# A change to a kernel

A Trainium2 kernel in Tile. Each change is traced through the code before it is run; then its result is given, and at the end why.

## The inputs

From the reference program:

~~~python
D_MODEL = 1024
BATCH = 1
SEQ = 512
DEPTH = 2
GRID_W = 64
CTX_LEN = 256
N_Q_HEADS = 8
N_KV_HEADS = 2
HEAD_DIM = 64
ATTN_WIDTH = N_Q_HEADS * HEAD_DIM
KV_WIDTH = N_KV_HEADS * HEAD_DIM
Q_BLOCK = 128
ROPE_THETA = 10000.0
POOL_WINDOWS = (2, 4, 8, 16)
N_POOL_GROUPS = 4
POOL_GROUP_DIM = 128
POOL_WIDTH = N_POOL_GROUPS * POOL_GROUP_DIM
MIX_IN_WIDTH = ATTN_WIDTH + 2 * KV_WIDTH + POOL_WIDTH
MIX_OUT_WIDTH = ATTN_WIDTH + POOL_WIDTH
CONV_WIDTH = D_MODEL
CONV_K = 3
N_EXPERTS = 16
EXPERT_FF = 1024
CAPACITY_FACTOR = 2
NORM_EPS = 1e-6
DEEPNORM_ALPHA = (2 * DEPTH) ** 0.25
DEEPNORM_BETA = (8 * DEPTH) ** -0.25
kernel_name = 'hybrid_flow_trunk_gqa_pool_shortconv_ecmoe'
_drawn_inputs = setup_inputs
def setup_inputs(seed: int = 0) -> dict:
    key = jax.random.key(seed)
    ks = jax.random.split(key, 24)
    f32 = jnp.float32
    n_even = (DEPTH + 1) // 2
    n_odd = DEPTH // 2
    def dense(k, shape, fan_in, mult=1.0):
        return jax.random.normal(k, shape, f32) * (mult * fan_in ** -0.5)
    def gain(k, shape):
        return 1.0 + 0.02 * jax.random.normal(k, shape, f32)
    def small(k, shape):
        return 0.02 * jax.random.normal(k, shape, f32)
    return {
        'x': jax.random.normal(ks[0], (BATCH, SEQ, D_MODEL), f32),
        'c': jax.random.normal(ks[1], (BATCH, D_MODEL), f32),
        'ctx': jax.random.normal(ks[2], (BATCH, CTX_LEN, D_MODEL), f32),
        'c_ctx': jax.random.normal(ks[3], (D_MODEL,), f32),
        'w_mod': dense(ks[4], (DEPTH, D_MODEL, 6 * D_MODEL), D_MODEL, 0.5),
        'b_mod': 0.01 * jax.random.normal(ks[5], (DEPTH, 6 * D_MODEL), f32),
        'ln_mix_g': gain(ks[6], (DEPTH, D_MODEL)),
        'ln_mix_b': small(ks[7], (DEPTH, D_MODEL)),
        'ln_ffn_g': gain(ks[8], (DEPTH, D_MODEL)),
        'ln_ffn_b': small(ks[9], (DEPTH, D_MODEL)),
        'w_mix_in': dense(ks[10], (n_even, D_MODEL, MIX_IN_WIDTH), D_MODEL),
        'q_norm_g': gain(ks[11], (n_even, HEAD_DIM)),
        'k_norm_g': gain(ks[12], (n_even, HEAD_DIM)),
        'w_pool_grp': dense(ks[13], (n_even, N_POOL_GROUPS, POOL_GROUP_DIM, POOL_GROUP_DIM), POOL_GROUP_DIM),
        'pool_scale': gain(ks[14], (n_even, POOL_WIDTH)),
        'w_mix_out': dense(ks[15], (n_even, MIX_OUT_WIDTH, D_MODEL), MIX_OUT_WIDTH, DEEPNORM_BETA),
        'w_conv_in': dense(ks[16], (n_odd, D_MODEL, 3 * CONV_WIDTH), D_MODEL),
        'conv_w': dense(ks[17], (n_odd, CONV_K, CONV_WIDTH), CONV_K),
        'w_conv_out': dense(ks[18], (n_odd, CONV_WIDTH, D_MODEL), CONV_WIDTH, DEEPNORM_BETA),
        'w_router': dense(ks[19], (DEPTH, D_MODEL, N_EXPERTS), D_MODEL),
        'w_exp_gate': dense(ks[20], (DEPTH, N_EXPERTS, D_MODEL, EXPERT_FF), D_MODEL),
        'w_exp_up': dense(ks[21], (DEPTH, N_EXPERTS, D_MODEL, EXPERT_FF), D_MODEL),
        'w_exp_down': dense(ks[22], (DEPTH, N_EXPERTS, EXPERT_FF, D_MODEL), EXPERT_FF, DEEPNORM_BETA),
    }
def setup_inputs(seed=0):
    import zlib
    import numpy as np
    out = dict(_drawn_inputs(seed))
    spreads = {}
    factors = {'ctx': 8.0,
     'c_ctx': 7.531,
     'b_mod': 8.0,
     'q_norm_g': 8.0,
     'k_norm_g': 8.0,
     'pool_scale': 8.0}
    for name, (base, spread) in spreads.items():
        noise = np.random.default_rng([zlib.crc32(name.encode()), seed]).standard_normal(out[name].shape)
        drawn = base * np.exp(spread * noise) if base else spread * noise
        out[name] = __import__('jax').numpy.asarray(drawn.astype(out[name].dtype))
    for name, factor in factors.items():
        out[name] = (out[name] * factor).astype(out[name].dtype)
    return out
~~~

## The kernel

This version passes the check below. Parts that the changes do not touch are left out, as marked.

~~~python
from contextlib import ExitStack
import numpy as np
import concourse.bass as bass
import concourse.tile as tile
from concourse import mybir
F32 = mybir.dt.float32
F32R = mybir.dt.float32r
BF16 = mybir.dt.bfloat16
AF = mybir.ActivationFunctionType
ALU = mybir.AluOpType
AX = mybir.AxisListType
PSUM = bass.MemoryType.PSUM
P = 128
D = 1024
KO = D // P
S = 512
TT = S // P
C = 256
NH = 8
NKV = 2
HD = 64
KH = KO // 2
KEYS = S + C
KT = KEYS // P
NE = 16
CAP = 64
EPS = 1e-6
ALPHA = (2 * 2) ** 0.25
WIN = (2, 4, 8, 16)
NEG = -1.0
PAD = 8
PW = S + 2 * PAD
_C = {}
def _const_layout():
    off = 0
    for name, n in (("ident", P), ("tri", P), ("cos", TT * HD), ("sin", TT * HD), ("iota", CAP),
                    ("slot1", 1), ("selb", P), ("inv", 4 * 16)):
        _C[name] = (off, n)
        off += n
    return off
NCONST = _const_layout()
def _const_array():
    a = np.zeros((P, NCONST), np.float32)
    def put(name, v):
        o, n = _C[name]
        a[:, o:o + n] = np.asarray(v, np.float32).reshape(P, n)
# ... lines 47 to 69 left out
_V = {}
def _vec_layout():
    off = 0
    for name, n in (("cond", KO * 2), ("bcol", 2 * 6 * KO), ("lng", 3 * KO), ("lnb", 3 * KO),
                    ("pscale", 4), ("convw", 3 * KO), ("wr", 2 * KO * NE), ("sel2", 2)):
        _V[name] = (off, n)
        off += n
    return off
NVEC = _vec_layout()
def _cols(v):
    v = np.asarray(v)
    return np.moveaxis(v.reshape(v.shape[:-1] + (KO, P)), -1, 0)
def _pk(w):
    w = np.asarray(w)
    k, n = w.shape
    return np.ascontiguousarray(w.reshape(k // P, P, n).transpose(1, 0, 2))
def _side(w):
    return np.stack([_pk(v) for v in np.split(np.asarray(w), 2, 1)])
def _half(w):
    return np.ascontiguousarray(_pk(w).reshape(P, 2, KO // 2, -1).transpose(1, 0, 2, 3))
# ... lines 90 to 94 left out
    def put(name, v):
        a, n = _V[name]
        vec[:, a:a + n] = v.reshape(P, n)
# ... lines 98 to 133 left out
class Trunk:
    def __init__(self, nc, tc, ins, out, ctx):
        self.nc, self.tc, self.ins, self.out, self.ctx = nc, tc, ins, out, ctx
        self.n = 0
    def dump(self, name, ap):
        if getattr(self, "dbg", None) is None:
            return
        o = self.nc.dram_tensor("dbg_" + name, tuple(ap.shape), ap.dtype, kind="ExternalOutput").ap()
        self.nc.gpsimd.dma_start(o, ap)
        self.dbg[name] = 1
    def cv(self, name, rows=P):
        o, n = _C[name]
        return self.cst[:rows, o:o + n]
    def vv(self, name):
        o, n = _V[name]
        return self.vec[:, o:o + n]
    def block(self, b, dt=F32, n=4096):
        self.n += 1
        return self.base.tile([P, n], dt, tag=f"B{b}" if isinstance(b, int) else b, name=f"blk{b}_{self.n}")
    def load(self, b, src, n, parts=1):
        t = self.block(b)
        for i in range(parts):
            s = slice(i * n // parts, (i + 1) * n // parts)
            self.nc.sync.dma_start(t[:, s], src[:, s])
        return t
    def next_load(self, b):
        it = self.queue.pop(0) if self.queue else None
        if it:
            name, src, n = it
            self.w[name] = (self.load(b, src, n, 4 if f"_{NE - 1}_1" in name and name[0] == "d" else 1), b)
        else:
            self.freed.append(b)
    def rows(self):
        return self.base.tile([P, 512], F32, name="rows", tag="rows")
    def split(self, hi, lo, src, eng=None):
        nc = self.nc
        nc.scalar.copy(hi, src)
        (eng or nc.vector).tensor_tensor(lo, src, hi.bitcast(F32), ALU.subtract)
    def mm3(self, out, ah, al, bh, bl, start, stop):
        mm = self.nc.tensor.matmul
        mm(out, ah, bh, start=start, stop=False)
        mm(out, ah, bl, start=False, stop=False)
        mm(out, al, bh, start=False, stop=stop)
    def rsqrt(self, r, v, pool):
        nc = self.nc
        n = list(v.shape)
        t = pool.tile(n, F32, name="rs_t", tag="rs_t", bufs=2)
        nc.scalar.activation(t, v, AF.Ln)
        nc.scalar.activation(r, t, AF.Exp, scale=-0.5)
        self.newton(r, v, t)
    def newton(self, r, v, t):
        nc = self.nc
        if v.shape[1] == 1:
            nc.vector.scalar_tensor_tensor(t, r, v, r, ALU.mult, ALU.mult)
        else:
            nc.vector.tensor_tensor(t, r, r, ALU.mult)
            nc.vector.tensor_tensor(t, t, v, ALU.mult)
        nc.vector.tensor_scalar(t, t, -0.5, 1.5, ALU.mult, ALU.add)
        nc.vector.tensor_tensor(r, r, t, ALU.mult)
    def ln_row(self, i, pool, scale):
        nc = self.nc
        t = pool.tile([P, D], F32, name="gb", tag="gb", bufs=2)
        for h in range(2):
            p_b = self.bank(name="p_gb")
            for j in range(4):
                q = 8 * i + 4 * h + j
                nc.tensor.matmul(p_b[:, j * P:j * P + P], self.cv("ident")[0:64, q:q + 1].to_broadcast([64, P]),
                                 self.lnr, start=True, stop=True)
            nc.scalar.activation(t[:, h * 512:h * 512 + 512], p_b, AF.Copy, scale=scale)
        return t
    def residual(self, tt, gb):
        nc = self.nc
        a, n = self.A[:, tt, :], self.H[:, tt, :]
        nc.gpsimd.tensor_tensor(a, n, gb[0], ALU.mult)
        nc.gpsimd.tensor_tensor(a, a, gb[1], ALU.add)
    def bank(self, tag="sc", shape=(P, 512), name="p"):
        return self.ps.tile(list(shape), F32, tag=tag, name=f"{name}_{tag}", bufs=4 if tag == "sc" else 1)
    def mod_a(self, W, R, rows):
        nc = self.nc
        W = W.rearrange("p (k n) -> p k n", k=KO)
        for k in range(KO):
            c = 32 * (k % 4)
            nc.tensor.matmul(R[c:c + 32, :], self.condp[:, k, :], W[:, k], start=k < 4, stop=k >= 4)
        nc.scalar.copy(rows, R)
    def mod_cols(self, layer, g, j, rows, pc, dst, sel):
        nc = self.nc
        for b in range(4):
            nc.tensor.matmul(pc[:, 2 * b:2 * b + 2], rows[:, b * P:(b + 1) * P], sel,
                             start=True, stop=True)
        bias = self.vv("bcol").rearrange("p (l i k) -> p l i k", l=2, i=6)[:, layer, 3 * g:3 * g + 2, 2 * j:2 * j + 2]
        p4 = pc[:, 0:8].rearrange("p (t k s) -> p s t k", t=2, k=2)
        for s in range(dst.shape[1]):
            nc.vector.tensor_tensor(dst[:, s, :, 2 * j:2 * j + 2], p4[:, s], bias, ALU.add)
    def mod_item(self, layer, i, misc, dve=False, pool=None):
        nc = self.nc
        name = f"m{layer}_{i}"
        st = {}
        def first():
            W, b = self.w[name]
            st["rows"] = self.rows()
            self.mod_a(W, misc("mod_R"), st["rows"])
            self.next_load(b)
        def sums(k0, k1):
            W, b = self.w[name]
            W = W.rearrange("p (k n) -> p k n", k=KO)
            if k0 == 0:
                st["rows"] = self.rows() if pool is None else pool.tile([P, 512], F32, name="m_acc", bufs=2)
            a = st["rows"]
            for k in range(k0, k1):
                c = self.condp[:, k, 0:1]
                if pool is not None and k < KH:
                    t = pool.tile([P, 512], F32, name="m_tmp") if k else a
                    nc.gpsimd.tensor_tensor(t, W[:, k], c.to_broadcast([P, 512]), ALU.mult)
                    if k:
                        nc.gpsimd.tensor_tensor(a, a, t, ALU.add)
                elif k == 0:
                    nc.vector.tensor_scalar(a, W[:, k], c, None, ALU.mult)
                else:
                    nc.vector.scalar_tensor_tensor(a, W[:, k], c, a, ALU.mult, ALU.add)
            if k1 == KO:
                self.next_load(b)
        one = self.cv("tri")[:, P - 1:P]
        def second():
            rows = st["rows"]
            g, j = divmod(i, 6)
            if j < 4:
                m = self.mlat[:, g]
                self.mod_cols(layer, g, j, rows, misc("mod_pc"), m[:, None],
                              one.to_broadcast([P, 2]) if dve else self.vv("sel2"))
                if j == 3:
                    self.fold(self.FG if g else self.NG, m, 2 * layer if g else 1)
                return
            hf = j - 4
            p_b = misc("mod_b")
            sel = one.to_broadcast([P, P]) if dve else self.cv("selb")
            if g == 0:
                nc.tensor.matmul(p_b, sel, rows, start=True, stop=True)
                sl = self.m2b[:, hf * 512:(hf + 1) * 512]
                nc.vector.tensor_tensor(sl, p_b, sl, ALU.add)
            else:
                r = slice(64 * hf, 64 * hf + 64)
                nc.tensor.matmul(p_b[r, :], sel[:, 0:64], rows, start=True, stop=True)
                nc.vector.tensor_tensor(self.m5b[r, :], p_b[r, :], self.m5b[r, :], ALU.add)
        return (lambda: sums(0, 4), lambda: sums(4, KO), second) if dve else (first, second)
    def load_gates(self, layer, m2b, eng=None):
        nc = self.nc
        b = self.ins["bmod"][layer:layer + 1]
        self.m2b = m2b
        eng = eng or nc.gpsimd
        eng.dma_start(m2b, b[:, 2 * D:3 * D].broadcast_to([P, D]))
        for hf in range(2):
            o = 5 * D + hf * 512
            eng.dma_start(self.m5b[64 * hf:64 * hf + 64, :], b[:, o:o + 512].broadcast_to([64, 512]))
    def fold(self, GB, m, ln):
        nc = self.nc
        g = self.vv("lng")[:, ln * KO:(ln + 1) * KO]
        b = self.vv("lnb")[:, ln * KO:(ln + 1) * KO]
        nc.vector.tensor_scalar(m[:, 1], m[:, 1], 1.0, None, ALU.add)
        nc.vector.tensor_tensor(GB[:, 0], g, m[:, 1], ALU.mult)
        nc.vector.tensor_tensor(GB[:, 1], b, m[:, 1], ALU.mult)
        nc.vector.tensor_tensor(GB[:, 1], GB[:, 1], m[:, 0], ALU.add)
    def run(self):
        nc, tc, ctx, ins = self.nc, self.tc, self.ctx, self.ins
        self.base = base = ctx.enter_context(tc.tile_pool(name="base", bufs=1))
        self.cst = base.tile([P, NCONST], F32, name="cst")
        self.vec = base.tile([P, NVEC], F32, name="vec")
        nc.sync.dma_start(self.vec, ins["vec"])
        self.condp = base.tile([P, KO, 32], F32, name="condp")
        self.identb = base.tile([NE, NE], BF16, name="identb")
        self.mlat = base.tile([P, 2, 2, KO], F32, name="mlat")
        self.FG = base.tile([P, 2, KO], F32, name="FG")
        self.NG = base.tile([P, 2, KO], F32, name="NG")
        self.m5b = base.tile([P, 512], F32, name="m5b")
        self.slotT = base.tile([P, TT, NE], F32, name="slotT")
        self.gateT = base.tile([P, TT, NE], F32, name="gateT")
        self.smc = base.tile([P, 4], F32, name="smc")
        self.slotb = base.tile([NE, S], BF16, name="slotb")
        self.lnr = base.tile([64, P], F32, name="lnr")
# ... lines 312 to 314 left out
        def item(name, ap):
            pat = {3: "p a b -> p (a b)", 4: "p a b c -> p (a b c)"}[len(ap.shape)]
            return name, ap.rearrange(pat), int(np.prod(ap.shape[1:]))
        def experts(l):
            return [item(f"{n}{l}_{e}_{h}", ins["w" + n][l, e, h])
                    for e in range(NE) for n in ("g", "u", "d") for h in range(2)]
        ci = [item(f"ci{f}", ins["wci"][f]) for f in range(KO)]
# ... lines 322 to 332 left out
    def layer0_mixer(self):
        nc, tc, ins, base = self.nc, self.tc, self.ins, self.base
        ident = self.cv("ident")
        with ExitStack() as st:
            pool = st.enter_context(tc.tile_pool(name="l0", bufs=1))
            ps = st.enter_context(tc.tile_pool(name="l0ps", bufs=1, space=PSUM))
            bk = lambda tag, name, n=512, bufs=1: ps.tile([P, n], F32, tag=tag, name=name, bufs=bufs)
            misc = lambda name: bk("misc", name)
            wgrp = pool.tile([P, 4, P], F32, name="wgrp")
            identr = pool.tile([P, P], F32R, name="identr")
            ones = pool.tile([P, 1], F32, name="ones")
            zero = pool.tile([P, 1], F32, name="zero")
            mc = pool.tile([P, 2, 2, KO], F32, name="mc")
            kH = pool.tile([P, NKV, KEYS], F32R, name="kH")
            kL = pool.tile([66, NKV, KEYS], F32R, name="kL")
            v = pool.tile([P, KT, NKV * HD], F32, name="v")
            ms = [pool.tile([P, TT, P], F32R, name=f"ms{i}") for i in range(2)]
            junk = pool.tile([P, KEYS], BF16, name="junk")
            nmx = pool.tile([P, NH, TT], F32, name="nmx")
            sm = pool.tile([P, NH, TT], F32, name="sm")
            ri = pool.tile([P, NH, TT], F32, name="ri")
            with ExitStack() as s2:
                qp = s2.enter_context(tc.tile_pool(name="l0q", bufs=1))
                gq = qp.tile([P, 2 * HD], F32, name="gq")
                khl = qp.tile([P, 2 * KT, P], F32R, name="khl")
                ssk, rk, tk = (qp.tile([P, 2 * KT], F32, name=f"k_{i}") for i in range(3))
                ssq, rq, tq = (qp.tile([P, TT, NH], F32, name=f"q_{i}") for i in range(3))
# ... lines 360 to 371 left out
                def load_pair(p):
                    k = slice(2 * p, 2 * p + 2)
                    if p == 2:
                        wq[1] = self.block(2)
                    kk = slice(2 * p % KH, 2 * p % KH + 2)
                    nc.sync.dma_start(xl3[:, k], ins["xl"][:, k])
                    nc.sync.dma_start(wq3(p // 2)[:, kk], ins["wqkv"][p // 2][:, kk])
                    nc.sync.dma_start(xk3[:, k], ins["xctx"][:, k])
# ... lines 380 to 398 left out
                uc = base.tile([P, KO, 2, C], F32R, tag="A", name="uc")
                wr = base.tile([P, 2, 2, 768], F32R, tag="H", name="wring")
                def mod0(p):
                    rows = self.rows()
                    self.mod_a(wm[p], misc("mod_R"), rows)
                    return rows
                def mod0_cols(p, rows):
                    self.mod_cols(0, 0, p, rows, misc("mod_pc"), mc, self.vv("sel2"))
                    sc = mc[:, :, 1, 2 * p:2 * p + 2]
                    nc.vector.tensor_scalar(sc, sc, 1.0, None, ALU.add)
                def prep(k):
                    w = wq3(k // KH)[:, k % KH]
                    self.split(wr[:, k % 2, 0], wr[:, k % 2, 1], w)
                    for s, (xx, hi, lo) in enumerate(((xl3, uH[:, k], uL[:, k]), (xk3, uc[:, k, 0], uc[:, k, 1]))):
                        nc.vector.tensor_scalar(xx[:, k], xx[:, k], mc[:, s, 1, k:k + 1], mc[:, s, 0, k:k + 1],
                                                ALU.mult, ALU.add)
                        self.split(hi, lo, xx[:, k])
                def mm_q(k):
                    for t in range(TT):
                        sl = slice(t * P, (t + 1) * P)
                        self.mm3(psq[t], uH[:, k, sl], uL[:, k, sl], wr[:, k % 2, 0, 0:512], wr[:, k % 2, 1, 0:512],
                                 k == 0, k == KO - 1)
                def mm_kv(k):
                    for t in (4, 5, 0, 1, 2, 3):
                        hi, lo = (uH[:, k], uL[:, k]) if t < TT else (uc[:, k, 0], uc[:, k, 1])
                        sl = slice((t % TT) * P, (t % TT + 1) * P)
                        self.mm3(pskv[t // 2][:, t % 2], hi[:, sl], lo[:, sl], wr[:, k % 2, 0, 512:768],
                                 wr[:, k % 2, 1, 512:768], k == 0 and t % 2 == 0, k == KO - 1 and t % 2 == 1)
# ... lines 427 to 475 left out
                qs = base.tile([P, NH, S], F32R, tag="A", name="qs")
                x = base.tile([P, TT, D], F32, tag="H", name="H")
# ... lines 478 to 483 left out
                def pb_mm(g, k0=0, k1=KO):
                    if k0 == 0:
                        pgs[g] = bk("T", "psp", bufs=2)
                    pg = pgs[g]
                    sl = slice(g * P, (g + 1) * P)
                    for k in range(k0, k1):
                        self.mm3(pg, wph[:, k, sl], wpl[:, k, sl], uH[:, k], uL[:, k], k == 0, k == KO - 1)
                def pb_out(g):
                    nc.scalar.copy(pp[:, g, PAD:PAD + S], pgs[g])
                def r_norm(r, ss, t):
                    nc.vector.tensor_scalar(ss, ss, 1.0 / HD, EPS, ALU.mult, ALU.add)
                    nc.scalar.activation(t, ss, AF.Ln)
                    nc.scalar.activation(r, t, AF.Exp, scale=-0.5)
                    self.newton(r, ss, t)
# ... lines 498 to 513 left out
                def q_rope(t):
                    s3 = psq[t].rearrange("p (h d) -> p h d", d=HD)
                    nc.scalar.activation(sq[:, t % 2], s3, AF.Square)
                    tb = [tab[:, 0, i, t][:, None, :].to_broadcast([P, NH, HD]) for i in range(2)]
                    nc.vector.tensor_tensor(oq[:, t], s3, tb[0], ALU.mult)
                    for e in range(2):
                        nc.vector.tensor_tensor(wo[:, t % 2, :, half(e)], s3[:, :, half(1 - e)], tb[1][:, :, half(e)],
                                                ALU.mult)
                    nc.vector.tensor_reduce(ssq[:, t], sq[:, t % 2], AX.X, ALU.add)
                def q_add(t, eng):
                    eng.tensor_tensor(oq[:, t], oq[:, t], wo[:, t % 2], ALU.add)
                def q_norm(t0):
                    for t in (t0, t0 + 1):
                        nc.vector.tensor_tensor(oq[:, t], oq[:, t], rq[:, t, :, None].to_broadcast([P, NH, HD]),
                                                ALU.mult)
                        nc.scalar.copy(qhl[:, t % 2, :, 0:HD], oq[:, t])
                    for t in (t0, t0 + 1):
                        q = qhl[:, t % 2]
                        nc.vector.tensor_tensor(q[:, :, HD:P], oq[:, t], q[:, :, 0:HD].bitcast(F32), ALU.subtract)
                def k_trans():
                    p2 = bk("S", "ktr", 1024, 2)
                    pts = [p2[:, 0:512], p2[:, 512:1024], bk("o", "ktr")]
                    pts = [q.rearrange("p (t h c) -> p t h c", t=2, h=NKV) for q in pts]
                    for m in range(2 * KT):
                        nc.tensor.matmul(pts[m // 4][:, m // 2 % 2, m % 2], khl[:, m], identr, start=True, stop=True)
                    for i, pt in enumerate(pts):
                        d = lambda a: a[:, :, 2 * i * P:(2 * i + 2) * P].rearrange("p h (t c) -> p t h c", t=2)
                        cp = (nc.scalar.copy, nc.vector.tensor_copy)
                        cp[i == 1](d(kH[0:64]), pt[0:64])
                        cp[i > 0](d(kH[64:128]), pt[0:64])
                        cp[i == 1](d(kL[0:64]), pt[64:128])
                def q_trans(t, tag="o"):
                    sl = slice(t * P, (t + 1) * P)
                    for g in range(2):
                        pt = (misc("qtr") if g else bk(tag, "qtr", bufs=1 + (tag == "T"))).rearrange("p (h c) -> p h c", h=4)
                        for i in range(4):
                            nc.tensor.matmul(pt[:, i], qhl[:, t % 2, 4 * g + i], identr, start=True, stop=True)
                        if g:
                            nc.scalar.copy(qs[:, 4 * g:4 * g + 4, sl], pt)
                        else:
                            nc.vector.tensor_copy(qs[:, 4 * g:4 * g + 4, sl], pt)
                            nc.gpsimd.tensor_copy(qm[0:64, 0, :, sl], qs[0:64, 0:2, sl])
                def s_tile(h, t):
                    kv = h // 4
                    sl = slice(t * P, (t + 1) * P)
                    p = bk("S", "p_s", 1024, 2)[:, 0:KEYS]
                    for a, b in ((0, 512), (512, KEYS)):
                        nc.tensor.matmul(p[:, a:b], qs[:, h, sl], kH[:, kv, a:b], start=True, stop=False)
                        nc.tensor.matmul(p[:, a:b], qs[0:64, h, sl], kL[0:64, kv, a:b], start=False, stop=True)
                    nc.vector.tensor_reduce(nmx[:, h, t:t + 1], p, AX.X, ALU.max, negate=True)
                    nc.scalar.activation(junk, p, AF.Exp, bias=nmx[:, h, t:t + 1], accum_out=sm[:, h, t:t + 1])
                pair = lambda a, t: a[:, t:t + 2].rearrange("p t h -> p (t h)")
                def s_row(t):
                    for h in range(2):
                        s_tile(h, t)
                mods = [self.mod_item(0, i, misc) for i in (6, 7, 8, 9, 4, 5, 10, 11)]
                steps = list(mods.pop(0))
                step = lambda: steps.pop(0)()
                pb_mm(0)
                pb_mm(1)
# ... lines 574 to 598 left out
                q_trans(3)
                s_row(2)
                step()
            self.attention(pool, ps, identr, kH, kL, v, pp, wgrp, qs, qm, ms, nmx, sm, ri, s_tile, pb_mm, pb_out, mods, step)
        self.ps = self.ctx.enter_context(tc.tile_pool(name="sums", bufs=1, space=PSUM))
        with tc.tile_pool(name="l0m", bufs=1) as wk:
            self.mix_out(0, self.apH, self.apL, self.wmix, self.other_half, self.b6, wk, [(1, i) for i in range(4)],
                         ((0, 4), (2, 1, 7), (6,)))
    def x_load(self):
        self.H = self.base.tile([P, TT, D], F32, tag="H", name="H")
        self.nc.gpsimd.dma_start(self.H, self.ins["x"])
    def attention(self, pool, ps, identr, kH, kL, v, pp, wgrp, qs, qm, ms, nmx, sm, ri, s_tile, pb_mm, pb_out, mods, mod_step):
        nc, tc, ins, base = self.nc, self.tc, self.ins, self.base
        ident = self.cv("ident")
        bk = lambda tag, name, n=512, bufs=1: ps.tile([P, n], F32, tag=tag, name=name, bufs=bufs)
        misc = lambda name: bk("misc", name)
        hx = self.H.rearrange("p t d -> p (t d)")
        wa, wb = (hx[:, (4 + i) * PW:(5 + i) * PW] for i in range(2))
        pd = hx[:, 6 * PW:6 * PW + S]
        self.wmix = [[], []]
        def w_tiles(h, blocks):
            t = [base.tile([P, KO, 512], F32R, tag=b, name=f"wmo{h}{b}") for b in blocks]
            self.wmix[h] = [(t[0][:, k], t[1][:, k]) for k in range(KO)]
        with tc.tile_pool(name="l0a", bufs=1) as wk:
            def m_prep(h):
                m = ms[h % 2]
                if h > 1:
                    nc.gpsimd.tensor_copy(qm[0:64, (h // 2) % 2, h % 2], qs[0:64, h])
                nc.vector.tensor_copy(m[:, :, 64], nmx[:, h, :])
                nc.vector.tensor_tensor(m[:, :, 65], nmx[:, h, :], m[:, :, 64].bitcast(F32), ALU.subtract)
            def m_rows(h):
                m = ms[h % 2]
                p_m = misc("p_m")
                for t in range(TT):
                    nc.tensor.matmul(p_m[:, t * P:(t + 1) * P], m[:, t, :], identr, start=True, stop=True)
                nc.vector.tensor_copy(qm[64:66, (h // 2) % 2, h % 2], p_m[64:66])
            def pool_group(g):
# ... lines 636 to 652 left out
            def pool_mm(g):
                pg = misc("p_g")
                nc.tensor.matmul(pg, wgrp[:, g], pd, start=True, stop=True)
                pT = wk.tile([P, 512], F32, name="pT")
                nc.scalar.activation(pT, pg, AF.Copy, scale=self.vv("pscale")[:, g:g + 1])
                self.split(apH[:, 4 + g], apL[:, 4 + g], pT)
            def norm(i, osb, rb):
                h2 = slice(2 * i, 2 * i + 2)
                nc.vector.reciprocal(ri[:, h2], sm[:, h2])
                rb = rb.rearrange("p (t h d) -> p t h d", t=TT, h=2)
                (nc.gpsimd if i < 3 else nc.vector).tensor_copy(
                    rb, ri[:, h2].rearrange("p h t -> p t h")[:, :, :, None].to_broadcast([P, TT, 2, HD]))
                def fin(bank=misc):
                    p_r = bank("p_r")
                    for t in range(TT):
                        nc.tensor.transpose(p_r[:, t * P:(t + 1) * P], rb[:, t].rearrange("p h d -> p (h d)"), ident)
                    nc.vector.tensor_tensor(osb, osb, p_r, ALU.mult)
                    self.split(apH[:, i], apL[:, i], osb)
                return fin
            def pv(i, kt, p_o, pts):
                kv = i // 2
                for a in range(2):
                    nc.tensor.matmul(p_o[64 * a:64 * a + 64], v[:, kt, kv * HD:(kv + 1) * HD], pts[a],
                                     start=kt == 0, stop=kt == KT - 1)
            def end_pair(i, p_o):
                osb = wk.tile([P, 512], F32, name="osb", bufs=2) if i < 3 else ptv[:, 5]
                rb = wk.tile([P, TT * P], F32, name="rb") if i < 3 else self.rows()
                nc.scalar.copy(osb, p_o)
                return norm(i, osb, rb)
# ... lines 682 to 698 left out
            for i in range(4):
# ... lines 700 to 706 left out
                for kt in range(KT):
                    sl = slice(kt * P, (kt + 1) * P)
                    pts = []
                    for a in range(2):
                        p_t = bk("T", "p_t", bufs=2)
                        nc.tensor.matmul(p_t, kH[:, kv, sl], qs[:, 2 * i + a], start=True, stop=False)
                        nc.tensor.matmul(p_t, kL[0:66, kv, sl], qm[0:66, i % 2, a], start=False, stop=True)
                        pt = ptv[:, (2 * kt + a) % 6]
                        nc.scalar.activation(pt, p_t, AF.Exp)
                        pts.append(pt)
                    if kt == 3:
                        pool_mm(i)
                        if i == 3:
                            self.x_load()
                    if kt >= 4 and i < 3:
                        m_rows(2 * i + 2 + kt - 4)
                    for _ in range(2):
                        if todo:
                            h, t = todo.pop(0)
                            s_tile(h, t)
                            if t == TT - 1:
# ... lines 728 to 735 left out
                    lag = (i, kt, pts)
                    if late:
                        late.pop(0)()
                    if fin:
                        late.insert(0, fin)
                        fin = None
                    if i == 3:
                        if kt == 0:
                            w_tiles(0, ("B0", "B4"))
                        for k in ((0, 1), (2,), (3,), (4, 5), (6,), (7,))[kt]:
                            self.split(*self.wmix[0][k], wmo[0][:, k])
                p_prev = p_o
            self.next_load(3)
            pv(*lag[:2], p_prev, lag[2])
            while late:
                late.pop(0)()
            self.last_pair = end_pair(3, p_prev)
        def other_half():
            w_tiles(1, ("A", "B2"))
            for k in range(KO):
                self.split(*self.wmix[1][k], wmo[1][:, k])
            self.next_load(5)
        self.other_half = other_half
    def mix_out(self, layer, aH, aL, w, others, sp, wk, mods, free):
        nc, tc = self.nc, self.tc
        H, m2b, FG = self.H, self.m2b, self.FG
        Y = H if layer == 0 else self.A
        wr = self.vv("wr").rearrange("p (l k e) -> p l k e", l=2, k=KO)[:, layer]
        misc = lambda name: self.bank(name=name)
        steps = [s for l, i in mods for s in self.mod_item(l, i, misc, True, wk)]
        tmp = [sp[:, i * 512:i * 512 + 512] for i in range(2)]
        us = [sp[:, (2 + i) * 512:(3 + i) * 512].rearrange("p (k n) -> p k n", k=KH) for i in range(3)]
        wg = wk.tile([P, KO, NE], F32, name="wg")
        cc = wk.tile([P, 2, NE], F32, name="cc")
        lg = wk.tile([P, 2, NE], F32, name="lg")
        l0 = wk.tile([P, TT, NE], F32, name="l0")
        one = wk.tile([P, 1], F32, name="one1")
        st = wk.tile([P, TT, 4, 6], F32, name="o_st")
        mvs = wk.tile([P, TT, 2], F32, name="o_mv")
        rr = wk.tile([P, TT, 3], F32, name="o_r")
        rt = wk.tile([P, TT, 1], F32, name="o_rt")
        nc.gpsimd.memset(one, 1.0)
        ws = wk.tile([P, 2, NE], F32, name="ws")
# ... lines 779 to 782 left out
        def consts():
            pc = misc("p_cc")[:, 0:2 * NE].rearrange("p (a e) -> p a e", a=2)
            nc.tensor.matmul(pc, one.to_broadcast([P, P]), ws, start=True, stop=True)
            nc.vector.tensor_copy(cc, pc)
        def project(t, n0, n1):
            sl = slice(t * P, (t + 1) * P)
            p_y = self.bank(name="p_y")[:, 0:n1 - n0]
            o = 512 * (n0 // 512)
            ks = (4, 5, 6, 7, 0, 1, 2, 3) if layer == 0 else range(KO)
            for j, k in enumerate(ks):
                if layer == 0 and t + n0 == 0 and k == 3:
                    self.last_pair(misc)
                wh, wl = (v[:, n0 - o:n1 - o] for v in w[n0 // 512][k])
                self.mm3(p_y, aH[:, k, sl], aL[:, k, sl], wh, wl, j == 0, j == KO - 1)
            return p_y
        def evac(t, n0, n1, p_y):
            y, m = Y[:, t, n0:n1], tmp[t % 2][:, 0:n1 - n0]
            nc.vector.tensor_tensor(m, p_y, m2b[:, n0:n1], ALU.mult)
            if layer == 0:
                nc.vector.scalar_tensor_tensor(y, y, ALPHA, m, ALU.mult, ALU.add)
            else:
                nc.vector.tensor_tensor(y, y, m, ALU.add)
            for q in range(n0 // 256, n1 // 256):
                nc.vector.bn_stats(st[:, t, q], Y[:, t, q * 256:q * 256 + 256])
        def norm_a(t):
            mv, r = mvs[:, t], rr[:, t]
            nc.vector.bn_aggr(mv, st[:, t])
            nc.vector.tensor_scalar(r[:, 0:1], mv[:, 1:2], EPS, None, ALU.add)
            nc.scalar.activation(rt[:, t], r[:, 0:1], AF.Ln)
            nc.scalar.activation(r[:, 1:2], rt[:, t], AF.Exp, scale=-0.5)
            nc.vector.tensor_scalar(r[:, 2:3], mv[:, 0:1], -1.0, None, ALU.mult)
            nc.vector.scalar_tensor_tensor(l0[:, t], cc[:, 0], r[:, 2:3], l0[:, t], ALU.mult, ALU.add)
        def norm_b(t):
            r = rr[:, t]
            self.newton(r[:, 1:2], r[:, 0:1], rt[:, t])
        def apply(t):
            r = rr[:, t]
            nc.vector.tensor_tensor(r[:, 2:3], r[:, 2:3], r[:, 1:2], ALU.mult)
            nc.scalar.activation(H[:, t], Y[:, t], AF.Identity, bias=r[:, 2:3], scale=r[:, 1:2])
        def trans(t, j0, j1):
            pt = self.bank(shape=(P, 4, P), name="p_tr")[:, 0:j1 - j0]
            for j in range(j0, j1):
                nc.tensor.transpose(pt[:, j - j0], Y[:, t, j * P:(j + 1) * P], self.cv("ident"))
            if j0 % 4 == 0:
                ut[j0 // 4, t] = us[(t + j0) % 3]
            nc.scalar.copy(ut[j0 // 4, t][:, j0 % 4:j0 % 4 + j1 - j0], pt)
        def logits(t, h):
            for k in range(KH):
                nc.tensor.matmul(p_ls[t % 2], ut[h, t][:, k], wg[:, KH * h + k], start=k == 0, stop=k == KH - 1)
            if h == 0:
                nc.scalar.copy(l0[:, t], p_ls[t % 2])
        def softmax(t):
            g, r, l = self.gateT[:, t], rr[:, t], lg[:, t % 2]
            nm, sm = self.smc[:, 2 * (t % 2):2 * (t % 2) + 1], self.smc[:, 2 * (t % 2) + 1:2 * (t % 2) + 2]
            nc.vector.tensor_tensor(l, p_ls[t % 2], l0[:, t], ALU.add)
            nc.vector.scalar_tensor_tensor(l, l, r[:, 1:2], cc[:, 1], ALU.mult, ALU.add)
            nc.vector.tensor_reduce(nm, l, AX.X, ALU.max, negate=True)
            nc.scalar.activation(g, l, AF.Exp, bias=nm, accum_out=sm)
            nc.vector.reciprocal(sm, sm)
            nc.vector.tensor_scalar(g, g, sm, None, ALU.mult)
        def turn(t):
            nc.tensor.transpose(p_a[:, t * P:(t + 1) * P], self.gateT[:, t], self.cv("ident"))
        def step(n):
            for _ in range(min(n, len(steps))):
                steps.pop(0)()
        for t in range(TT):
            p_y = project(t, 0, 512)
            if t == 0:
                consts()
                p_ls = [self.bank(q, (P, NE), "p_l") for q in "gu"]
                p_a = self.bank("d", (NE, S), "p_a")
            else:
                trans(t - 1, 0, 4)
            if t > 1:
                logits(t - 2, 0)
            evac(t, 0, 512, p_y)
            if t == 0:
                others()
            step((1, 1, 2, 1)[t])
        for b in free[0]:
            self.next_load(b)
        for t in range(TT):
            lt = t == TT - 1
            for n0, n1 in ((512, 768), (768, 1024)) if lt else ((512, 1024),):
                p_y = project(t, n0, n1)
# ... lines 868 to 873 left out
                        logits(*((3, 0) if t == 1 else (t - 2, 1)))
                else:
                    logits(t - 1, 1)
                evac(t, n0, n1, p_y)
                if n0 == 512 and lt:
                    softmax(t - 2)
            step((2, 2, 2, 1)[t])
            norm_a(t)
            if t > 1:
                softmax(t - 2 + lt)
            norm_b(t)
            if t in (1, 2):
                apply(t - 1)
        assert not steps
        for b in free[1]:
            self.next_load(b)
        trans(t, 4, 6)
        trans(t, 6, 8)
        for q in range(3):
            turn(q)
        logits(t, 1)
        softmax(t)
        turn(t)
        for q in (t - 1, t):
            apply(q)
        self.routing = (layer, p_a, sp, free[2])
    def topk(self, layer, aff, sp, free, steps):
        nc, tc = self.nc, self.tc
        ident = self.cv("ident")
        with tc.tile_pool(name=f"tk{layer}", bufs=1) as wk:
            tri = wk.tile([P, P], BF16, name="trib")
            ones = tri[:, P - 1:P].to_broadcast([P, P])
            nc.gpsimd.tensor_copy(tri, self.cv("tri"))
            m8 = sp[:NE, 0:64].rearrange("p (r i) -> p r i", r=8)
            work = sp[:NE, 5 * 512:6 * 512]
            cur = aff
            for r in range(CAP // 8):
                nc.vector.max(m8[:, r], cur)
                nc.vector.match_replace(work, m8[:, r], cur, NEG)
                cur = work
                if r % 2 == 0 and steps:
                    steps.pop(0)()
            mask = work
            nc.vector.tensor_scalar(mask, work, NEG, None, ALU.is_equal)
            pm = self.bank("tr", (P, TT, NE), "p_mask")
            for t in range(TT):
                nc.tensor.transpose(pm[:, t], mask[:, t * P:(t + 1) * P], ident[:NE, :NE])
            mT = wk.tile([P, TT, NE], BF16, name="maskT")
            nc.vector.tensor_copy(mT, pm)
            pc = self.bank("sc", (P, TT, NE), "p_cum")
            for t in range(TT):
                for a in range(t + 1):
                    nc.tensor.matmul(pc[:, t], tri if a == t else ones, mT[:, a], start=a == 0, stop=a == t)
            nc.vector.tensor_tensor(self.slotT, pc, mT, ALU.mult)
            pr = self.bank("tr", (NE, S), "p_slot")
            for t in range(TT):
                nc.tensor.transpose(pr[:, t * P:(t + 1) * P], self.slotT[:, t, :], ident)
            nc.scalar.copy(self.slotb, pr)
            for b in free:
                self.next_load(b)
    def moe(self, layer):
        nc, tc, ins = self.nc, self.tc, self.ins
        last = layer == 1
        H = self.H
        if layer == 0:
            self.A = self.base.tile([P, TT, D], F32, tag="A", name="A")
        A = self.A
        with tc.tile_pool(name=f"ex{layer}", bufs=2) as wk:
            gb = []
            rows = [lambda v=v: gb.append(self.ln_row(4 * layer + v, wk, ALPHA)) for v in range(2)]
            self.topk(*self.routing, rows + [lambda: [self.residual(t, gb) for t in range(TT)]])
            nc.scalar.preload_act_table_set("silu_and_others")
            xes, sels = {}, {}
            def sel_build(g, e0=0, e1=2):
                if e0 == 0:
                    sels[g] = wk.tile([P, TT, 2, CAP], F32, name="sel", tag="sel")
                    xes[g] = wk.tile([P, KO, 2, CAP], F32, name="xe")
                n = e1 - e0
                nc.vector.tensor_tensor(
                    sels[g][:, :, e0:e1],
                    self.slotT[:, :, 2 * g + e0:2 * g + e1, None].to_broadcast([P, TT, n, CAP]),
                    self.cv("iota")[:, None, None, :].to_broadcast([P, TT, n, CAP]), ALU.is_equal)
            def gather(g, j0, j1, e0=0, e1=2):
# ... lines 957 to 963 left out
                for j in range(j0, j1):
                    o = xes[g][:, j, e0:e1].rearrange("p e s -> p (e s)")
                    if e1 - e0 == 1 and j % 2:
                        nc.vector.tensor_scalar(o, pg[:, j - j0], self.FG[:, 0, j:j + 1], self.FG[:, 1, j:j + 1],
                                                ALU.mult, ALU.add)
# ... lines 969 to 971 left out
            def product(tag, lhs, name):
                o = self.bank(tag)
                for h in range(2):
                    W, b = self.w[f"{name}_{h}"]
                    W = W.rearrange("p (k n) -> p k n", k=KH)
                    for kk in range(KH):
                        k = h * KH + kk
                        for hf in range(2):
                            nc.tensor.matmul(o[64 * hf:64 * hf + 64], lhs(k), W[:, kk, hf * 512:hf * 512 + 512],
                                             start=k == 0, stop=k == KO - 1)
                    self.next_load(b)
                return o
            def scatter_sel(e):
                pb = self.bank(name="p_sb")
                nc.tensor.matmul(pb, self.identb[:, e:e + 1].to_broadcast([NE, P]), self.slotb, start=True, stop=True)
                st = wk.tile([P, S], F32R, name="st")
                nc.vector.tensor_scalar(st, pb, self.cv("slot1"), None, ALU.is_equal)
                return st
            def split_y(p_d):
                ye = wk.tile([P, 512], F32, name="ye", tag="hid", bufs=1)
                yp = wk.tile([P, 2, 512], F32R, name="yp", bufs=1)
                nc.vector.tensor_tensor(ye, p_d, self.m5b, ALU.mult)
                for hf in range(2):
                    r, q = slice(64 * hf, 64 * hf + 64), slice(64 - 64 * hf, 128 - 64 * hf)
                    nc.scalar.copy(yp[r, hf], ye[r])
                    nc.vector.tensor_tensor(yp[q, hf], ye[r], yp[r, hf].bitcast(F32), ALU.subtract)
                return yp
            def scatter(e, st, yp, t, sums=None):
                pp = [self.bank(name="p_sc") for _ in range(2)]
                for hf in range(2):
                    nc.tensor.matmul(pp[hf], st[:, t * P:(t + 1) * P], yp[:, hf], start=True, stop=True)
                for hf in range(2):
                    a = A[:, t, hf * 512:hf * 512 + 512]
                    nc.vector.scalar_tensor_tensor(a, pp[hf], self.gateT[:, t, e:e + 1], a, ALU.mult, ALU.add,
                                                   accum_out=None if sums is None else sums[:, t, hf:hf + 1])
# ... lines 1007 to 1010 left out
            for e in range(NE):
                xe = xes[e // 2]
                p_g = product("g", lambda k: xe[:, k, e % 2], f"g{layer}_{e}")
                sg = wk.tile([P, 512], F32, name="sg", bufs=1)
# ... lines 1015 to 1019 left out
                hid = wk.tile([P, 512], F32, name="hid", bufs=1)
# ... lines 1021 to 1029 left out
                hT = wk.tile([P, 4, P], F32, name="hT", bufs=1)
# ... lines 1031 to 1038 left out
            hs = wk.tile([P, TT, 2], F32, name="l_hs", bufs=1)
            nm = wk.tile([P, TT, 1], F32, name="l_nm", bufs=1)
            r = wk.tile([P, TT, 3], F32, name="l_r", bufs=1)
            junk = wk.tile([P, D], BF16, name="junk", tag="sg", bufs=1)
            def total(t, bn=False):
                if bn:
                    st = wk.tile([P, 2, 6], F32, name="l_st", bufs=1)
                    mv = wk.tile([P, 2], F32, name="l_mv", bufs=1)
# ... lines 1047 to 1056 left out
            def rstd(t0, t1):
                v = r[:, t0:t1, 0]
                nc.vector.tensor_scalar(v, v, 1.0 / D, EPS, ALU.mult, ALU.add)
                self.rsqrt(r[:, t0:t1, 1], v, wk)
            if last:
                def scaled(t):
                    nc.vector.scalar_tensor_tensor(H[:, t], A[:, t], nm[:, t], gb[0], ALU.add, ALU.mult)
                def finish(t):
                    for i in range(2):
                        hs = slice(i * 512, i * 512 + 512)
                        h = H[:, t, hs]
                        if t < 2:
                            nc.scalar.activation(h, A[:, t, hs], AF.Identity, bias=r[:, t, 2:3], scale=r[:, t, 1:2])
                            nc.gpsimd.tensor_tensor(h, h, gb[0][:, hs], ALU.mult)
                            nc.gpsimd.tensor_tensor(h, h, gb[1][:, hs], ALU.add)
                        else:
                            nc.vector.scalar_tensor_tensor(h, h, r[:, t, 1:2], gb[1][:, hs], ALU.mult, ALU.add)
                        nc.sync.dma_start(self.out[:, t, hs], h)
# ... lines 1075 to 1088 left out
                def norm(t0):
                    rstd(t0, t0 + 2)
                    for t in (t0, t0 + 1):
                        nc.vector.tensor_scalar(H[:, t], A[:, t], nm[:, t], r[:, t, 1:2], ALU.add, ALU.mult)
# ... lines 1093 to 1110 left out
    def post1(self, b, g, wk):
        nc = self.nc
        sl = slice(b * 256, b * 256 + 256)
        u = wk.tile([P, 2, 256], F32, name="u1t", tag="sel")
# ... lines 1115 to 1124 left out
    def conv_in(self, out, r, n0, n1):
        uH, uL = self.u1
        for k in range(KO):
            self.mm3(out[:, n0:n1], r[:, 0, k], r[:, 1, k], uH[:, k, n0:n1], uL[:, k, n0:n1], k == 0, k == KO - 1)
    def open_conv(self):
        self.rblk, self.ublk = self.freed[-4:-2], self.freed[-2:]
        self.ring = [self.block(b, F32R).rearrange("p (i s k c) -> p i s k c", i=2, s=2, k=KO) for b in self.rblk]
        self.rs = [self.prep_conv(i, self.nc.gpsimd) for i in range(4)]
        self.next_load(self.w["ci0"][1])
        self.u1 = [self.block(b, F32R).rearrange("p (k n) -> p k n", k=KO) for b in self.ublk]
    def prep_conv(self, i, eng=None):
        f, b = divmod(i, 3)
        raw = self.w[f"ci{f}"][0][:, :3072].rearrange("p (b k c) -> p b k c", b=3, k=KO)[:, (1, 2, 0)[b]]
        r = self.ring[(i // 2) % 2][:, i % 2]
        self.split(r[:, 0], r[:, 1], raw, eng)
        return r
    def layer1_mixer(self):
        nc, tc, ins, base = self.nc, self.tc, self.ins, self.base
        uH, uL = self.u1
        with tc.tile_pool(name="l1", bufs=1) as pool:
            gH = pool.tile([P, KO, S], F32R, name="gH")
            gL = pool.tile([P, KO, S], F32R, name="gL")
            rx, ry = self.rblk
            hx = base.tile([P, TT, D], F32, tag="H", name="H")
# ... lines 1149 to 1158 left out
            def out_rows(i):
                r = self.ring[(i // 2) % 2][:, i % 2].rearrange("p s k c -> p s (k c)")
                for q in range(2):
                    n = slice(q * 512, q * 512 + 512)
                    wo.append((r[:, 0, n], r[:, 1, n]))
                    self.split(*wo[-1], wraw[0][:, len(wo) - 1])
# ... lines 1165 to 1201 left out
            self.next_load(self.w["wco0"][1])
            def other_half():
                wu = [self.block(q, F32R).rearrange("p (k n) -> p k n", k=KO) for q in self.ublk]
                w[1] += [(wu[0][:, k], wu[1][:, k]) for k in range(KO)]
                for k in range(KO):
                    self.split(*w[1][k], wraw[1][:, k])
                self.next_load(self.w["wco1"][1])
            self.mix_out(1, gH, gL, w, other_half, self.block(bt), pool, [],
                         (self.rblk, self.ublk, (bt,)))
_OUT = "out"
def kernel(**inputs):
# ... lines 1213 to 1216 left out
    ins = {k: nc.dram_tensor(k, v.shape, mybir.dt.from_np(v.dtype), kind="ExternalInput").ap()
           for k, v in arrays.items()}
    out = nc.dram_tensor(_OUT, (P, TT, D), F32, kind="ExternalOutput").ap()
# ... lines 1220 to 1226 left out
~~~

## The check

Each version is built for the chip and then run in the instruction-level simulator with its race detector on. The run must end, and the outputs must be finite and agree with the reference within bounds. A version can fail by a data race, a semaphore race, a deadlock, NaN or inf, wrong values, a read of memory that it has not written, or a refusal by the build. The simulator fills memory that was never written with NaN and refuses most reads of bytes that still belong to an earlier tile. Tile gives a tile its slot at its first write; tiles of one tag take their slots in the order in which the code first writes them, while other ready work may be reordered; a deadlock over slots is found when the kernel is built.

## Change 1, to the kernel above

~~~diff
--- before.py
+++ after.py
@@ -224,7 +224,7 @@
         p4 = pc[:, 0:8].rearrange("p (t k s) -> p s t k", t=2, k=2)
         for s in range(dst.shape[1]):
             nc.vector.tensor_tensor(dst[:, s, :, 2 * j:2 * j + 2], p4[:, s], bias, ALU.add)
-    def mod_item(self, layer, i, misc, dve=False, pool=None):
+    def mod_item(self, layer, i, misc, dve=False, pool=None, kp=0):
         nc = self.nc
         name = f"m{layer}_{i}"
         st = {}
@@ -237,11 +237,11 @@
             W, b = self.w[name]
             W = W.rearrange("p (k n) -> p k n", k=KO)
             if k0 == 0:
-                st["rows"] = self.rows() if pool is None else pool.tile([P, 512], F32, name="m_acc", bufs=2)
+                st["rows"] = self.rows() if kp in (0, KO) else pool.tile([P, 512], F32, name="m_acc", bufs=2)
             a = st["rows"]
             for k in range(k0, k1):
                 c = self.condp[:, k, 0:1]
-                if pool is not None and k < KH:
+                if k < kp:
                     t = pool.tile([P, 512], F32, name="m_tmp") if k else a
                     nc.gpsimd.tensor_tensor(t, W[:, k], c.to_broadcast([P, 512]), ALU.mult)
                     if k:
@@ -274,7 +274,7 @@
                 r = slice(64 * hf, 64 * hf + 64)
                 nc.tensor.matmul(p_b[r, :], sel[:, 0:64], rows, start=True, stop=True)
                 nc.vector.tensor_tensor(self.m5b[r, :], p_b[r, :], self.m5b[r, :], ALU.add)
-        return (lambda: sums(0, 4), lambda: sums(4, KO), second) if dve else (first, second)
+        return (lambda: sums(0, kp or KH), lambda: sums(kp or KH, KO), second) if dve else (first, second)
     def load_gates(self, layer, m2b, eng=None):
         nc = self.nc
         b = self.ins["bmod"][layer:layer + 1]
@@ -602,7 +602,7 @@
             self.attention(pool, ps, identr, kH, kL, v, pp, wgrp, qs, qm, ms, nmx, sm, ri, s_tile, pb_mm, pb_out, mods, step)
         self.ps = self.ctx.enter_context(tc.tile_pool(name="sums", bufs=1, space=PSUM))
         with tc.tile_pool(name="l0m", bufs=1) as wk:
-            self.mix_out(0, self.apH, self.apL, self.wmix, self.other_half, self.b6, wk, [(1, i) for i in range(4)],
+            self.mix_out(0, self.apH, self.apL, self.wmix, self.other_half, self.b6, wk, [(1, 0, 4), (1, 1, 4), (1, 2, 4), (1, 3, 8)],
                          ((0, 4), (2, 1, 7), (6,)))
     def x_load(self):
         self.H = self.base.tile([P, TT, D], F32, tag="H", name="H")
@@ -762,7 +762,7 @@
         Y = H if layer == 0 else self.A
         wr = self.vv("wr").rearrange("p (l k e) -> p l k e", l=2, k=KO)[:, layer]
         misc = lambda name: self.bank(name=name)
-        steps = [s for l, i in mods for s in self.mod_item(l, i, misc, True, wk)]
+        mods = [self.mod_item(l, i, misc, True, wk, kp) for l, i, kp in mods]
         tmp = [sp[:, i * 512:i * 512 + 512] for i in range(2)]
         us = [sp[:, (2 + i) * 512:(3 + i) * 512].rearrange("p (k n) -> p k n", k=KH) for i in range(3)]
         wg = wk.tile([P, KO, NE], F32, name="wg")
@@ -842,9 +842,10 @@
             nc.vector.tensor_scalar(g, g, sm, None, ALU.mult)
         def turn(t):
             nc.tensor.transpose(p_a[:, t * P:(t + 1) * P], self.gateT[:, t], self.cv("ident"))
-        def step(n):
-            for _ in range(min(n, len(steps))):
-                steps.pop(0)()
+        plan = [[(0, 0)], [(0, 1)], [(1, 0)], [(0, 2)], [(1, 1), (2, 0)], [(1, 2)], [(2, 1), (3, 0), (3, 1)], [(2, 2)]]
+        def step(q):
+            for i, s in plan[q] if mods else ():
+                mods[i][s]()
         for t in range(TT):
             p_y = project(t, 0, 512)
             if t == 0:
@@ -858,7 +859,7 @@
             evac(t, 0, 512, p_y)
             if t == 0:
                 others()
-            step((1, 1, 2, 1)[t])
+            step(t)
         for b in free[0]:
             self.next_load(b)
         for t in range(TT):
@@ -877,14 +878,13 @@
                 evac(t, n0, n1, p_y)
                 if n0 == 512 and lt:
                     softmax(t - 2)
-            step((2, 2, 2, 1)[t])
+            step(TT + t)
             norm_a(t)
             if t > 1:
                 softmax(t - 2 + lt)
             norm_b(t)
             if t in (1, 2):
                 apply(t - 1)
-        assert not steps
         for b in free[1]:
             self.next_load(b)
         trans(t, 4, 6)
@@ -897,6 +897,7 @@
         for q in (t - 1, t):
             apply(q)
         self.routing = (layer, p_a, sp, free[2])
+        self.late = mods[3][2] if mods else None
     def topk(self, layer, aff, sp, free, steps):
         nc, tc = self.nc, self.tc
         ident = self.cv("ident")
@@ -944,6 +945,8 @@
             self.topk(*self.routing, rows + [lambda: [self.residual(t, gb) for t in range(TT)]])
             nc.scalar.preload_act_table_set("silu_and_others")
             xes, sels = {}, {}
+            if self.late:
+                self.late()
             def sel_build(g, e0=0, e1=2):
                 if e0 == 0:
                     sels[g] = wk.tile([P, TT, 2, CAP], F32, name="sel", tag="sel")
~~~

### Trace

1. The diff, in order.
   - `mod_item` gains `kp`. `rows` comes from tag "rows" when `kp in (0, KO)`, otherwise from tag `m_acc` (two slots).
   - The GpSimd share becomes `k < kp`.
   - The two sum stages become `sums(0, kp or KH)` and `sums(kp or KH, KO)`.
   - `layer0_mixer` passes four triples, with kp 4, 4, 4, 8.
   - `mix_out` keeps a list of stage tuples. `step(q)` follows `plan`, and the assert on leftover steps is removed.
   - `self.late` holds item 3's `second`, and `moe` calls it after `topk`. This touches `mlat`, `NG`, an "sc" bank and the "rows" slot.

2. Does the plan run each stage once? Item 0: stages 0, 1, 2 at q = 0, 1, 3. Item 1: q = 2, 4, 5. Item 2: q = 4, 6, 7. Item 3: stages 0 and 1 at q = 6, and stage 2 late. All twelve run once. With `mods` empty (layer 1), `plan[q] if mods else ()` yields nothing, and `self.late` becomes None.

3. Do the accumulators have slots? Items 0, 1, 2 take `m_acc`. Item 2's first write comes at q = 4, and item 0's last reader, the `mod_cols` matmuls, was traced at q = 3. Two slots suffice. `m_tmp` has one slot, and each product is consumed by the next add on GpSimd; Tile places the waits. This closes.

4. Does item 3's `rows` survive until `moe`? kp = 8 gives `self.rows()` from `base`, which outlives pool `l0m`. The earlier user of that tag is `end_pair(3)`'s `rb`, whose transposes run from `self.last_pair(misc)` in `project` at t = 0. `topk`, `ln_row` and `residual` take no "rows" tile. The bytes hold until `late` reads them.

5. Are the new GpSimd operands legal? Item 3's k = 4..7 now use `nc.gpsimd.tensor_tensor` on `W[:, k]`, a broadcast `condp` column and SBUF tiles, all F32. The Trainium skill's GPSIMD reference bars PSUM, and none is used. At k = 0, `t = a` writes the accumulator, so it is initialised. Fine.

6. Is the late fold correct? Item 3 gives divmod(3, 6) = (0, 3), so it fills columns 6:8 of `mlat[:, 0]` and then folds into `NG` with ln 1. Columns 0:6 come from items 0, 1, 2, finished at q = 3, 5, 7, all before `late`. `NG` is next wanted after the experts, for layer 1's input. `misc` there is `self.bank`, whose pool `sums` stays open. The values are right.

7. Where do block loads go? `sums` ends with `if k1 == KO: self.next_load(b)`. For kp = 4 the calls are `sums(0, 4)` without a load and `sums(4, 8)` with one load. For kp = 8 the calls are `sums(0, 8)`, k1 = 8, one load, then `sums(8, 8)`: `k0 == 0` is false, the loop is empty, `k1 == KO` is true, so a second `self.next_load(b)` runs. The plan executes both (3, 0) and (3, 1). Item 3's block is therefore handed out twice, whereas the passing code handed it out once.

8. What does the double hand-out do at first? `next_load` pops two queue entries and loads both with `tag=f"B{b}"`, bufs 1. Call them X and Y. Y's first write must wait for every reader of X. For expert weights, X is consumed before Y in program order, so this first pair only delays the prefetch. The names in `self.w` are distinct, so no wrong data arises here.

9. Does the surplus disappear? When X is used, `product` calls `next_load(b)`, and the same happens when Y is used. Block b thus keeps two places in the rotation, and every later queue entry falls one call earlier. Counting blocks: 0, 4, then 2, 1, 7, then 6 appear in the free lists, with 3 and 5 released in `attention` and `other_half`. That is eight blocks, now with nine places.

10. Which block holds item 3? If the queue runs m1_0..m1_3 and then experts, 3 and 5 receive m1_0 and m1_1, stage (0, 1) puts m1_2 in 3, and `free[0]` = (0, 4) now comes before (1, 1), so m1_3 lands in B0. The queue lines are left out, so this order is a model. Places then run 4, 5, 3, 0, 0, 2, 1, 7, 6 for successive expert halves.

11. Where does the rotation meet code that needs distinct blocks? `open_conv` takes `self.freed[-4:-2]` as ring and `self.freed[-2:]` as `u1`. `freed` grows only on a falsy queue entry, so the free places depend on the exact count of calls. The ring and both halves of `u1` must be live together: `conv_in` reads `r`, `uH` and `uL` in one product. If one tag appears twice among the four, the second tile's first write waits for a release that follows a product needing the second tile. That is a cycle.

12. Is a duplicate likely? Layer 0 has 16*6 = 96 expert halves. If four `ci` entries and then four empty entries follow, the empty ones are indices 100..103, and modulo nine they are places 1, 2, 3, 4: blocks 5, 3, 0, 0. Then `uH` and `uL` share B0. Even with only one B0 free, the other B0 place can hold a `ci` tile, whose split writes into the ring while the ring or `u1` tile in B0 waits for it. The queue's empty entries are not printed, so a harmless alignment remains possible.

13. Weighing. Steps 2 to 6 close. The certain fault is the second `next_load(b)` in step 7. It leaves values intact, because Tile tracks slot releases, but breaks the one-place-per-block rule that `open_conv` and the layer 1 tiles rest on. The expected first failure is a slot cycle found at the build. The uncertainty lies in the unprinted queue.

Verdict before the run: it deadlocks (chance of passing: 22 in 100).

### Result

The version deadlocked.

~~~text
DeadlockException: Deadlock detected!
Tile blk0_139_4432 (needed by I-4481, InstTensorTensor from kernel.py::171) is waiting for a slot of tag 'B0' of pool 'base' (bufs=1); all of that tag's slots are held by blk0_138_4431.
Tile u1t_4505 (needed by I-4511, InstActivation from kernel.py::1125) is waiting for a slot of tag 'sel' of pool 'ex0' (bufs=2); all of that tag's slots are held by u1t_4472, u1t_4482.
Tile blk2_140_4760 (needed by I-4761, InstDMACopy from kernel.py::157) is waiting for a slot of tag 'B2' of pool 'base' (bufs=1); all of that tag's slots are held by blk2_134_4406.
If the tiles on a line above must be live at the same time, raise bufs= for their tag or give some of them another tag.
  line 1223, in kernel: with tile.TileContext(nc) as tc:
~~~

## Trying a fix

Step 7 found this fault, and step 12 its form: line 171 is the second write of `split`, and consecutive `blk0_138_4431` and `blk0_139_4432` are `uH` and `uL`, both in `B0`. The waits on `sel` and `B2` likely follow. The empty `sums(8, 8)` must release nothing.

~~~diff
--- before.py
+++ after.py
@@ -251,5 +251,5 @@
                 else:
                     nc.vector.scalar_tensor_tensor(a, W[:, k], c, a, ALU.mult, ALU.add)
-            if k1 == KO:
+            if k0 < k1 == KO:
                 self.next_load(b)
         one = self.cv("tri")[:, P - 1:P]
~~~

Only a sum stage that covers a product now releases its block, so item 3 releases once, in `sums(0, 8)`, and eight blocks keep eight places. `ring` and `u1` then get four distinct tags. Item 1 still releases after `free[0]`, so block labels are permuted; left-out layer 1 code that relies on a fixed label could fail. The late `second` reads `rows`, which `base` keeps alive. No tile is added, so success is likely. Chance of passing: 87 in 100.

The patched version passed the check.

The patch cures the fault for the check: the run confirms that one release for item 3 removes the reported cycle, though it was not run on a chip. It gives up no part of the change; `(3, 1)` stays in `plan` as an empty call. That the waiting write goes into `uL` rests partly on left-out lines, as does the first try's "likely" for the other two waits. The permuted block labels did no harm here.

## Why change 1 failed

The deciding rule is in the code: a block tag has one slot, and `open_conv` takes its four blocks from `freed` for tiles that must be live together, so a block must have only one place in the rotation at a time. `next_load` does not check this; it appends a repeated `b` to `freed` as readily as a new one. Before the change the sums were split at the fixed index 4, so each stage had products to form and a single stage ended at `KO`.

On a chip. The build stops while the instructions are being ordered, so no program exists and nothing reaches a chip.

The trace in hindsight. Step 7 decided it, and steps 11 and 12 gave the form of the cycle, which the message bears out. The place order 4, 5, 3, 0, 0, 2, 1, 7, 6 and the remainders of 100 to 103 recount correctly, but steps 10 and 12 rested on left-out queue lines, the four `ci` entries being a guess. Step 11 is too narrow in one clause: `next_load` also appends to `freed` when the queue is empty. The result settles the doubt in steps 12 and 13 about a harmless alignment: there was none. The trace named no second fault, and the patched version showed none in the check.

To carry over. When a staged helper's split point becomes a parameter, run its extreme value by hand and count each side effect guarded by the end index. An empty stage can still release a buffer a second time, and the failure may appear only where the list of free blocks is later used.
